# A change to a kernel

A Trainium2 kernel in raw Bass. Each change is traced through the code before it is run; then its result is given, and at the end why.

## The inputs

From the reference program:

~~~python
D_MODEL = 1024
BATCH = 1
SEQ = 256
DEPTH = 2
CHUNK = 64
PLE_DIM = 256
EPS = 1e-6
N_EVEN = (DEPTH + 1) // 2
N_ODD = DEPTH // 2
MIX_WIDTH = D_MODEL
A_HEADS = 8
A_HEAD_DIM = MIX_WIDTH // 2 // A_HEADS
A_WIDTH = A_HEADS * A_HEAD_DIM
GMLP_BLOCK = 128
B_WIDTH = MIX_WIDTH - A_WIDTH
CONV_W = 3
AB_IN = 2 * A_WIDTH + 3 * B_WIDTH
C_HEAD_DIM = 128
C_HEADS = D_MODEL // C_HEAD_DIM
C_WIDTH = C_HEADS * C_HEAD_DIM
D_FF = ((8 * D_MODEL // 3 + 127) // 128) * 128
N_EXPERTS = 8
TOP_K = 2
E_FF = 7 * D_MODEL // 2
kernel_name = "hybrid_gmlp_shortconv_hgrn2_moe_trunk"
_drawn_inputs = setup_inputs
def setup_inputs(seed: int = 0) -> dict:
    key = jax.random.key(seed)
    ks = iter(jax.random.split(key, 32))
    f32 = jnp.float32
    def nrm(shape, scale):
        return jax.random.normal(next(ks), shape, f32) * scale
    return {
        "x": nrm((BATCH, SEQ, D_MODEL), 1.0),
        "p": nrm((DEPTH, BATCH, SEQ, PLE_DIM), 1.0),
        "norm_g": 1.0 + nrm((DEPTH, 4, D_MODEL), 0.1),
        "w_in_ab": nrm((N_EVEN, D_MODEL, AB_IN), D_MODEL ** -0.5),
        "a_ln_g": 1.0 + nrm((N_EVEN, A_WIDTH), 0.1),
        "a_ln_b": nrm((N_EVEN, A_WIDTH), 0.1),
        "a_ws": nrm((N_EVEN, A_HEADS, GMLP_BLOCK, GMLP_BLOCK), GMLP_BLOCK ** -0.5),
        "a_bs": 1.0 + nrm((N_EVEN, A_HEADS, GMLP_BLOCK), 0.1),
        "b_conv": nrm((N_EVEN, CONV_W, B_WIDTH), CONV_W ** -0.5),
        "w_out_ab": nrm((N_EVEN, MIX_WIDTH, D_MODEL), MIX_WIDTH ** -0.5),
        "ffn_w_gu": nrm((N_EVEN, D_MODEL, 2 * D_FF), D_MODEL ** -0.5),
        "ffn_w_down": nrm((N_EVEN, D_FF, D_MODEL), D_FF ** -0.5),
        "w_in_c": nrm((N_ODD, D_MODEL, 4 * C_WIDTH), D_MODEL ** -0.5),
        "lb_param": nrm((DEPTH, C_WIDTH), 0.5),
        "c_onorm_g": 1.0 + nrm((N_ODD, C_WIDTH), 0.1),
        "w_out_c": nrm((N_ODD, C_WIDTH, D_MODEL), C_WIDTH ** -0.5),
        "w_router": nrm((N_ODD, D_MODEL, N_EXPERTS), D_MODEL ** -0.5),
        "b_router": nrm((N_ODD, N_EXPERTS), 0.01),
        "e_w_gu": nrm((N_ODD, N_EXPERTS, D_MODEL, 2 * E_FF), D_MODEL ** -0.5),
        "e_w_down": nrm((N_ODD, N_EXPERTS, E_FF, D_MODEL), E_FF ** -0.5),
        "ple_w_proj": nrm((DEPTH, PLE_DIM, D_MODEL), PLE_DIM ** -0.5),
        "ple_w_gate": nrm((DEPTH, D_MODEL, D_MODEL), D_MODEL ** -0.5),
    }
def setup_inputs(seed=0):
    import zlib
    import numpy as np
    out = dict(_drawn_inputs(seed))
    spreads = {}
    factors = {}
    for name, (base, spread) in spreads.items():
        noise = np.random.default_rng([zlib.crc32(name.encode()), seed]).standard_normal(out[name].shape)
        drawn = base * np.exp(spread * noise) if base else spread * noise
        out[name] = __import__('jax').numpy.asarray(drawn.astype(out[name].dtype))
    for name, factor in factors.items():
        out[name] = (out[name] * factor).astype(out[name].dtype)
    return out
~~~

## The kernel

This version passes the check below. Parts that the changes do not touch are left out, as marked.

~~~python
from contextlib import ExitStack
import concourse.bass as bass
from concourse import mybir
ALU = mybir.AluOpType
ACT = mybir.ActivationFunctionType
AXX = mybir.AxisListType.X
F32 = mybir.dt.float32
F32R = mybir.dt.float32r
BF16 = mybir.dt.bfloat16
I32 = mybir.dt.int32
U8 = mybir.dt.uint8
P = 128
RING = 6
# ... lines 14 to 16 left out
N = 512
EPS = 1e-6
V_N00, V_N02, V_N10, V_N12, V_LB0, V_LB1, V_ABS, V_CONV, V_ON, V_COLS = 0, 8, 16, 24, 32, 40, 48, 56, 68, 76
def trunk(nc, x_d, pT_d, columns_d, norm_g, w_in_ab, a_ln_g, a_ln_b, wsT_d, w_out_ab, ffn_w_gu,
# ... lines 21 to 26 left out
    FF = ffn_w_down.shape[1]
    FB = FF // 256
    E = e_w_down.shape[1]
    EF = e_w_down.shape[2]
    EU = EF // N
    ITEM = 6 * EU
    CAP = 96
    MAIN = 4 * CAP
    XTRA = T * P * 2 // (CAP + 1)
    assert 3 * CAP >= T * P
    ITEMS = E + XTRA
# ... lines 38 to 43 left out
    G_PLE0 = G_FFN + 3 * FB
    G_INC = G_PLE0 + 5
    G_OUTC = G_INC + 16
    G_MOE = G_OUTC + 4
    assert G_MOE % RING == 0 and ITEM % RING == 0 and G_MOE % RAW == 0
    with ExitStack() as ctx:
# ... lines 50 to 54 left out
        w_hi = sb("w_hi", [P, RING, GW], F32R)
        w_lo = sb("w_lo", [P, RING, GW], F32R)
# ... lines 57 to 63 left out
        he = sb("he", [P, MAIN])
        SC = sb("SC", [P, 9 * 1024 + 8])
        ident = sb("ident", [P, P])
        ident16 = sb("ident16", [P, P], BF16)
        ones = sb("ones", [P, P], BF16)
        before = sb("before", [P, P], BF16)
# ... lines 70 to 86 left out
        PS = ctx.enter_context(nc.psum_tensor("PS", [P, 8, N], F32))
# ... lines 88 to 103 left out
        PAIRS = (FB - 3) // 2 - 1
# ... lines 105 to 109 left out
        hh = junk[:, :].bitcast(F32)[:, N:2 * N]
        selT = junk[:, :].bitcast(F32).rearrange("p (t n) -> p t n", t=T)[:, :, MAIN:N]
# ... lines 112 to 152 left out
        raw_full = [(sem(f"raw_full{i}a"), sem(f"raw_full{i}b")) for i in range(RING)]
        hi_done, lo_done, used = sem("hi_done"), sem("lo_done"), sem("used")
# ... lines 155 to 173 left out
        silu_done, h_ready, cur_step = sem("silu_done"), sem("h_ready"), sem("cur_step")
        hT_psum, hT_act, hT_ready = sem("hT_psum"), sem("hT_act"), sem("hT_ready")
# ... lines 176 to 200 left out
        def raw_slot(g):
            return g % RAW if g < G_MOE else g % RING
# ... lines 203 to 205 left out
        def raw_count(g, turns):
            if g < G_MOE:
                return turns * (16 * RING // RAW) + 16 * (g // RAW + 1)
            return turns * 16 + 16 * ((g - G_MOE) // RING + 1 + (G_MOE // RAW if g % RING < RAW else 0))
# ... lines 210 to 233 left out
        def _(sp):
            def load(g, src, turns=0, first=False):
                back = RAW if g < G_MOE or first else RING
                for s in range(2):
                    part = slice(s * HW, (s + 1) * HW)
                    if g >= RAW:
                        free = lo_done if g < G_MOE or first else used
                        sp.wait_ge(free, turns * 2 * RING + (2 * (g - back) + s + 1))
# ... lines 242 to 261 left out
            with sp.Fori(0, (FB - 1) // 2) as it:
# ... lines 263 to 265 left out
            load_down(G_PLE0 - 1, FB - 1)
# ... lines 267 to 283 left out
            def unit_gu(g, e, u, turns, first=False):
                for q in range(4):
                    if first and q == RAW:
                        sp.wait_ge(o_ready, T)
                    src = e_w_gu[bass.ds(e, 1), bass.ds(u * 4 + q, 1), :, :]
                    load(g + q, src.rearrange("e g p n -> p (e g n)"), turns, first and q < RAW)
            def unit_down(g, e, u, turns):
                for j in range(2):
                    for s in range(2):
                        src = dn[bass.ds(e, 1), bass.ds(u * (N * D) + (2 * j + s) * P * D, P * D)]
                        sp.wait_ge(used, turns * 2 * RING + (2 * (g + j - RING) + s + 1))
                        sp.dma_start(raw_part(g + j, s), src.rearrange("e (p m) -> p (e m)", p=P)).then_inc(
                            raw_full[raw_slot(g + j)][s], 16)
            def load_item(i, e, following):
                with sp.Fori(0, EU - 1) as u:
                    unit_gu(G_MOE + 4, e, u + 1, i * EU + u)
                    unit_down(G_MOE + 8, e, u, i * EU + u)
                if following is not None:
                    unit_gu(G_MOE + ITEM - 2, following, 0, i * EU)
                    unit_down(G_MOE + ITEM + 2, e, EU - 1, i * EU)
                else:
                    unit_down(G_MOE + ITEM - 2, e, EU - 1, i * EU)
                    load_proj(1, G_MOE + ITEM, i * EU)
# ... lines 307 to 311 left out
            last_item = sp.value_load(itab[0:1, 0:1], min_val=E - 1, max_val=ITEMS - 1)
            with sp.If(last_item > E - 1):
                with sp.Fori(E - 1, last_item) as i:
# ... lines 315 to 317 left out
            e = sp.value_load(itab[0:1, bass.ds(last_item - (E - 2), 1)], min_val=0, max_val=E - 1)
            load_item(last_item, e, None)
            load_gate(1, G_MOE + 1, last_item * EU + EU)
# ... lines 321 to 327 left out
        def _(pool):
# ... lines 329 to 333 left out
            step(pool.memset(ident[:, :], 0.0))
            step(pool.affine_select(out=ident[:, :], in_=ident[:, :], compare_op=ALU.not_equal, fill=1.0, base=0,
# ... lines 336 to 403 left out
            last_item = pool.value_load(itab[0:1, 0:1], min_val=E - 1, max_val=ITEMS - 1)
            with pool.Fori(1, last_item) as i:
                fetch_rows(i)
                write_rows(i)
            write_rows(last_item)
            pool.wait_ge(rows_written, last_item * 16 + 16)
            pool.wait_ge(gat_done, last_item * 2 + 4)
# ... lines 411 to 413 left out
            pool.wait_ge(used, last_item * (EU * 2 * RING) + (2 * (G_MOE + ITEM - 4)))
# ... lines 415 to 419 left out
        def _(pe):
            def split_matmul(out, a_hi, a_lo, b_hi, b_lo, start, stop):
                pe.matmul(out, a_hi, b_hi, start=start, stop=False, skip_group_check=True)
                pe.matmul(out, a_lo, b_hi, start=False, stop=False, skip_group_check=True)
                return pe.matmul(out, a_hi, b_lo, start=False, stop=stop, skip_group_check=True)
            banks_of = ((0, 1), (2, 3), (4, 5), (6, 7), (4, 6), (5, 7), (4, 1), (5, 2))
            OUT, OUT_FINAL = 4, 6
            def part(g, s, t, pair, h, first, last):
                for j in (2 * s, 2 * s + 1):
                    r = slice(j * N, (j + 1) * N)
                    tok = slice(t * P, (t + 1) * P)
                    m = split_matmul(PS[:, banks_of[pair][t], :], xT_hi[:, HK * h + j, tok], xT_lo[:, HK * h + j, tok],
                                     w_hi[:, g % RING, r], w_lo[:, g % RING, r],
                                     first and j == 0, last and j == HK - 1)
                return m
            def half_granule(g, pair, h, first, last, turns=0):
                for s in range(2):
                    pe.wait_ge(lo_done, turns * 2 * RING + (2 * g + s + 1))
                    for t in range(T):
                        m = part(g, s, t, pair, h, first, last)
                    m.then_inc(used, 1)
            def seg(g, pair, h, t, first, last, ready=None, closing=False, turns=0):
                if ready is not None:
                    pe.wait_ge(xT_ready, 2 * (ready + t) + h + 1)
                for s in range(2):
                    if t == 0:
                        pe.wait_ge(lo_done, turns * 2 * RING + (2 * g + s + 1))
                    m = part(g, s, t, pair, h, first, last)
                    if t == T - 1:
                        m.then_inc(used, 1)
# ... lines 450 to 452 left out
            def tile_by_tile(granules, ready, turn=(), closing=False, turns=0):
                for t in range(T):
                    for g, pair, h, first, last in granules:
                        if g == granules[-1][0] and t < len(turn):
                            turn[t]()
                        seg(g, pair, h, t, first, last, ready, closing and last, turns)
            def turn_half(src, t, b, final=False):
                for j in range(HK):
                    kt = HK * b + j
                    m = pe.transpose(PS[:, tile_bank(t, final) + b, j * P:(j + 1) * P], src[:, t, kt * P:(kt + 1) * P],
                                     ident[:, :])
# ... lines 464 to 472 left out
            def warm(n):
                for _ in range(n):
                    pe.matmul(PS[:, 2, :], zeros[:, 0:P], zeros[:, :], start=True, stop=True, skip_group_check=True)
            def hold(n, bank):
                for _ in range(n):
                    pe.matmul(PS[:, bank, :], zeros[:, 0:P], zeros[:, :], start=False, stop=True, skip_group_check=True)
# ... lines 479 to 490 left out
            for k in range(HK):
                for t in range(T):
                    c = (k % 2) * SEQ + t * P
                    m = pe.transpose(PS[:, 2 + k // 2, c:c + P], xb[:, t, k * P:(k + 1) * P], ident[:, :])
# ... lines 495 to 498 left out
            for k in range(HK):
                for t in range(T):
                    c = (k % 2) * SEQ + t * P
                    m = pe.transpose(PS[:, 4 + k // 2, c:c + P], bg[:, t, k * P:(k + 1) * P], ident[:, :])
# ... lines 503 to 507 left out
            for h in range(AH):
                o = PS[:, 2 + h // 4, (h % 4) * P:(h % 4 + 1) * P].rearrange("p (t d) -> p t d", t=T)
                m = pe.matmul(o, wsT[:, h, :], vc[:, :, h * AD:(h + 1) * AD], start=True, stop=True,
                              skip_group_check=True)
# ... lines 512 to 516 left out
            for k in range(HK):
                for t in range(T):
                    c = (k % 2) * SEQ + t * P
                    m = pe.transpose(PS[:, k // 2, c:c + P], ya[:, t, k * P:(k + 1) * P], ident[:, :])
# ... lines 521 to 532 left out
            def ffn_turn(n, b):
                pe.wait_ge(h_ready, n)
                hv = hh.rearrange("p (t q r) -> p t r q", t=T, r=2)
                for r in range(2):
                    for t in range(T):
                        c = (r * T + t) * P
                        m = pe.transpose(PS[:, 2 * (b % 2), c:c + P], hv[:, t, r, :], ident[:, :])
                m.then_inc(hT_psum, 1)
            def down_part(g, r, c, t, start, stop, turned=hT_views):
                w = slice(r * D + c * N, r * D + (c + 1) * N)
                return split_matmul(PS[:, 4 + 2 * t + c, :], turned[0][:, r * T + t, :], turned[1][:, r * T + t, :],
                                    w_hi[:, g % RING, w], w_lo[:, g % RING, w], start, stop)
            def down_half(g, r, turns=0, first=False):
                pe.wait_ge(lo_done, turns * 2 * RING + (2 * g + r + 1))
                for c in range(2):
                    for t in range(T):
                        m = down_part(g, r, c, t, first and r == 0, False)
                m.then_inc(used, 1)
            def ffn_down(g, n, turns=0, first=False):
                pe.wait_ge(hT_ready, n)
                for r in range(2):
                    down_half(g, r, turns, first)
            def ffn_last(g, n):
                pe.wait_ge(hT_ready, n)
                pe.wait_ge(lo_done, 2 * g + 2)
                for t in range(T):
                    for c in range(2):
                        for r in range(2):
                            m = down_part(g, r, c, t, False, r == 1, hT_last)
                            if t == T - 1 and c == 1:
                                m.then_inc(used, 1)
# ... lines 564 to 591 left out
            pe.wait_ge(hT_ready, FB - 1)
            down_half(G_FFN + 13, 0, PAIRS)
            ffn_turn(FB, 4)
            down_half(G_FFN + 13, 1, PAIRS)
            ffn_last(G_PLE0 - 1, FB)
            def proj_half(layer, g, kk, turns=0, counts=(1, 1)):
                pe.wait_ge(lo_done, turns * 2 * RING + (2 * g + kk + 1))
                for c in range(2):
                    for t in range(T):
                        a_hi, a_lo = (v[:, kk * T + t, :] for v in pT_split[layer])
                        w = slice(kk * D + c * N, kk * D + (c + 1) * N)
                        m = split_matmul(PS[:, embed_banks[layer][2 * c + t], :], a_hi, a_lo,
                                         w_hi[:, g % RING, w], w_lo[:, g % RING, w], kk == 0, kk == 1)
                if counts[kk]:
                    m.then_inc(used, counts[kk])
# ... lines 607 to 620 left out
            def proj_part(n, s):
# ... lines 622 to 625 left out
                m.then_inc(used, 1)
            def proj_quarter(n, s, t):
# ... lines 628 to 631 left out
                if t == T - 1:
                    m.then_inc(used, 1)
            def turn_heads(src, signal):
                for hd in range(HEADS):
                    for t in range(T):
                        c = (hd % 2) * SEQ + t * P
                        m = pe.transpose(PS[:, 4 + hd // 2, c:c + P], src[:, t, hd * P:(hd + 1) * P], ident[:, :])
                    if hd % 2:
                        m.then_inc(signal, 1)
            def level(n):
                pe.wait_ge(qk_ready, n + 1)
                for hd in range(HEADS):
                    for t in range(T):
                        if n == 0:
                            for a in range(0, P, 32):
                                c = (hd * T + t) * 32
                                strip = slice(t * P + a, t * P + a + 32)
                                m = pe.matmul(PS[a:a + 32, 4, c:c + 32], kT[:, hd, strip], qT[:, hd, strip],
                                              start=True, stop=True, skip_group_check=True)
                        elif n == 7:
                            c = (hd % 4 * T + t) * (P // 2)
                            half = slice(t * P, t * P + P // 2)
                            m = pe.matmul(PS[0:P // 2, level_bank(7) + hd // 4, c:c + P // 2], kT[:, hd, half],
                                          qT[:, hd, t * P + P // 2:(t + 1) * P], start=True, stop=True,
                                          skip_group_check=True)
                        elif n == 6:
                            for m_ in range(2):
                                a = m_ * (P // 2)
                                c = (hd % 4 * T + t) * (P // 2) + m_ * 32
                                m = pe.matmul(PS[a:a + 32, level_bank(6) + hd // 4, c:c + 32],
                                              kT[:, hd, t * P + a:t * P + a + 32],
                                              qT[:, hd, t * P + a + 32:t * P + a + 64], start=True, stop=True,
                                              skip_group_check=True)
                        else:
                            w = 2 ** (n - 1)
                            for a in range(0, P, 32):
                                c = (hd % 4 * T + t) * (P // 2) + a // 2
                                strip = slice(t * P + a, t * P + a + 32)
                                m = pe.matmul(PS[a:a + 32, level_bank(n) + hd // 4, c:c + 16].rearrange(
# ... lines 671 to 673 left out
                                              start=True, stop=True, skip_group_check=True)
# ... lines 675 to 711 left out
            def weigh_values(t):
                pe.wait_ge(attn_ready, t + 1)
                for hd in range(HEADS):
                    o = PS[:, o_bank(t) + hd // 4, (hd % 4) * P:(hd % 4 + 1) * P]
                    m = pe.matmul(o, attn[:, hd, t, :], iv[:, t, hd * HD:(hd + 1) * HD], start=True, stop=(t == 0),
                                  skip_group_check=True)
                    if t == 1:
                        m = pe.matmul(o, attx[:, hd, :], iv[:, 0, hd * HD:(hd + 1) * HD], start=False, stop=True,
                                      skip_group_check=True)
# ... lines 721 to 725 left out
            for hd in range(HEADS):
                m = pe.matmul(PS[:, 6 + hd // 4, (hd % 4) * P:(hd % 4 + 1) * P], kT[:, hd, 0:P], qT[:, hd, P:SEQ],
                              start=True, stop=True, skip_group_check=True)
# ... lines 729 to 742 left out
            for t in range(T):
# ... lines 744 to 747 left out
                for k in range(KT):
# ... lines 749 to 752 left out
                    m = pe.matmul(PS[:, 0, t * E:(t + 1) * E], x_cols[:, t, k, :], wr[:, k, :],
                                  start=(k == 0), stop=(k == KT - 1), skip_group_check=True)
# ... lines 755 to 758 left out
            pe.matmul(PS[:, 1, 0:E], before[:, :], chosen[:, 0, :], start=True, stop=True, skip_group_check=True)
            pe.matmul(PS[:, 1, E:2 * E], before[:, :], chosen[:, 1, :], start=True, stop=False, skip_group_check=True)
            pe.matmul(PS[:, 1, E:2 * E], ones[:, :], chosen[:, 0, :], start=False, stop=True,
                      skip_group_check=True).then_inc(cnt_done, 1)
            pe.matmul(PS[:, 4, 0:E], ones[:, :], chosen[:, 0, :], start=True, stop=False, skip_group_check=True)
            pe.matmul(PS[:, 4, 0:E], ones[:, :], chosen[:, 1, :], start=False, stop=True,
                      skip_group_check=True).then_inc(total_done, 1)
            def gather(quarter):
                for k in (2 * quarter, 2 * quarter + 1):
                    for t in range(T):
                        m = pe.matmul(PS[:, GATHERED[quarter], (k % 2) * P:(k % 2) * P + CAP], xn[:, t, k * P:(k + 1) * P],
                                      sel[:, t, 0:CAP], start=(t == 0), stop=(t == T - 1), skip_group_check=True)
                m.then_inc(gat_done, 1)
            def turn_sel():
                for t in range(T):
                    m = pe.matmul(PS[0:CAP, 3, t * P:(t + 1) * P], sel16[:, t, 0:CAP], ident16[:, :], start=True, stop=True,
                                  skip_group_check=True)
                m.then_inc(tsel_psum, 1)
            def turn_xg(n):
                pe.wait_ge(x_rows, n * 16)
                for k in range(KT):
                    m = pe.transpose(PS[:, 6 + k // HK, (k % HK) * P:(k % HK) * P + CAP], xg_rows[0:CAP, k * P:(k + 1) * P],
                                     ident[0:CAP, 0:CAP])
                    if k % HK == HK - 1:
                        m.then_inc(gat_done, 1)
            def turn_rows():
                for t in range(T):
                    for a in range(2):
                        for c in range(0, CAP, 32):
                            m = pe.matmul(PS[c:c + 32, 3, 0:2], sel16[:, t, c:c + 32], pick[:, t, a, :],
                                          start=(t == 0 and a == 0), stop=(t == T - 1 and a == 1), skip_group_check=True)
                m.then_inc(rows_psum, 1)
            def strips(bank, tokens, w, start, stop):
                for k in range(CAP // 32):
                    pe.matmul(PS[CAP:P, bank, k * P:(k + 1) * P], tokens[k], w[:, MAIN:N], start=start and k == 0, stop=stop,
                              skip_group_check=True)
                    m = pe.matmul(PS[32 * k:32 * (k + 1), bank, 0:MAIN], tokens[k], w[:, 0:MAIN], start=start, stop=stop,
                                  skip_group_check=True)
                return m
            def landed(g, s, turns):
                pe.wait_ge(raw_full[raw_slot(g)][s], raw_count(g, turns))
            def unit_gu(g, turns, sides=(0, 1), quarters=False):
                for side in sides:
                    for k in range(KT):
                        h, j = k // HK, k % HK
                        if quarters and j % 2 == 0:
                            pe.wait_ge((xg_act, xg_ready)[j // 2], h + 1)
                        granule = g + 2 * side + h
                        if j % 2 == 0:
                            landed(granule, j // 2, turns)
                        m = strips(side, [xe[:, k, c:c + 32] for c in range(0, CAP, 32)],
# ... lines 810 to 822 stand in the diff
                    tokens = [he[:, b * P + a:b * P + a + 32] for a in range(0, CAP, 32)]
                else:
                    tokens = [he[:, k * P + CAP:(k + 1) * P] for k in range(3)]
                return strips(4 + c, tokens, raw_part(g + j, r)[:, c * N:(c + 1) * N], start, stop)
            def unit_down(g, n, turns, first=False):
                pe.wait_ge(hT_ready, n)
                for j in range(2):
                    for r in range(2):
                        landed(g + j, r, turns)
                        for c in range(2):
                            m = down_round(g, j, r, c, first and j == 0 and r == 0, True)
                        m.then_inc(used, 1)
            def last_down(g, n, turns):
                pe.wait_ge(hT_ready, n)
                for j, r, c in ((0, 0, 0), (0, 0, 1), (0, 1, 0), (0, 1, 1), (1, 0, 0), (1, 1, 0), (1, 0, 1), (1, 1, 1)):
                    if c == 0:
                        landed(g + j, r, turns)
                    m = down_round(g, j, r, c, False, j == 1 and r == 1)
                    if c == 1:
                        m.then_inc(used, 1)
                    elif j == 1 and r == 1:
                        m.then_inc(y_half, 1)
            def item(i, last, first=False):
# ... lines 846 to 863 stand in the diff
                    pe.wait_ge(go_act, i * EU + u)
# ... lines 865 to 871 stand in the diff
                    pe.wait_ge(selT_ready, 1)
                    last_down(G_MOE + ITEM - 2, i * EU + (FB + EU), i * EU)
            warm(3)
            pe.wait_ge(xn_ready, T)
            pe.wait_ge(sel_ready, 1)
            for quarter in range(4):
                gather(quarter)
            unit_gu(G_MOE, 0, (0,), True)
            pe.wait_ge(sel_ready, 2)
            turn_rows()
            unit_gu(G_MOE, 0, (1,))
            item(0, False, True)
            pe.wait_ge(table_ready, 1)
            last_item = pe.value_load(itab[0:1, 0:1], min_val=E - 1, max_val=ITEMS - 1)
            with pe.Fori(1, last_item) as i:
                item(i, False)
            item(last_item, True)
            def scatter(t, c):
                pe.matmul(PS[:, (4, 1)[t] + c, :], selT[0:CAP, t, :], ye[0:CAP, c * N:(c + 1) * N], start=True, stop=True,
                          skip_group_check=True).then_inc(sc_done, 1)
            for c in range(2):
                pe.wait_ge(ye_act, c + 1)
                pe.wait_ge(ye_rest, c + 1)
                scatter(0, c)
            proj_half(1, G_MOE, 1, 0, (0, 2))
            for c in range(2):
                scatter(1, c)
# ... lines 899 to 906 left out
        def _(act):
            def hi(g, turns=0):
                for s in range(2):
                    part = slice(s * HW, (s + 1) * HW)
                    if g >= RING:
                        act.wait_ge(used, turns * 2 * RING + (2 * (g - RING) + s + 1))
                    act.wait_ge(raw_full[raw_slot(g)][s], raw_count(g, turns))
                    act.activation(w_hi[:, g % RING, part], raw_part(g, s), ACT.Copy).then_inc(hi_done, 1)
            def product(g, turns=0):
                act.wait_ge(used, turns * 2 * RING + 2 * g)
# ... lines 917 to 919 left out
            def xT_half(t, n, v, b, final=False):
                act.wait_ge(xT_psum, 2 * T * n + 2 * t + b + 1)
                if v is None:
                    act.activation(xT_hi[:, HK * b:HK * (b + 1), t * P:(t + 1) * P],
                                   PS[:, tile_bank(t, final) + b, :].rearrange("p (k c) -> p k c", k=HK),
                                   ACT.Copy).then_inc(xT_act, 1)
                    return
                for j in range(HK):
                    kt, src = HK * b + j, PS[:, tile_bank(t, final) + b, j * P:(j + 1) * P]
                    m = act.activation(xT_hi[:, kt, t * P:(t + 1) * P], src, ACT.Copy,
# ... lines 930 to 953 left out
            act.activation(sg[:, 0:1], ones[:, 0:1], ACT.Copy)
# ... lines 955 to 962 left out
            for k in range(KT):
                m = act.activation(wr[:, k, :], wr[:, k, :], ACT.Copy, scale=vcol[:, V_N12 + k:V_N12 + k + 1])
# ... lines 965 to 972 left out
            by_tile(xb, PS[:, 2:4, :], ACT.Copy, 0, xb_ready)
            his(9, 12)
            product(G_AB + 8)
            by_tile(bg, PS[:, 6:8, :], ACT.Copy, 0, bg_ready)
            act.wait_ge(cT_psum, 1)
            act.activation(cT[:, :, 2:SEQ + 2], PS[:, 2:4, :].rearrange("p b (k s) -> p (b k) s", k=2),
                           ACT.Copy).then_inc(cT_ready, 1)
# ... lines 980 to 982 left out
            act.activation(xT_hi[:, HK:KT, :], ybT, ACT.Copy).then_inc(yb_act, 1)
# ... lines 984 to 987 left out
            act.activation(xT_hi[:, 0:HK, :], PS[:, 0:2, :].rearrange("p b (k s) -> p (b k) s", k=2),
                           ACT.Copy).then_inc(ya_act, 1)
# ... lines 990 to 1007 left out
            def hT(n, b):
                act.wait_ge(hT_psum, n)
                act.activation(hT_hi[:, :], PS[:, b, :], ACT.Copy).then_inc(hT_act, 1)
# ... lines 1011 to 1037 left out
            hT(FB - 1, 2)
            ffn_block(1, PAIRS)
            act.wait_ge(hT_psum, FB)
            act.activation(hT_last[0], PS[:, 0, :].rearrange("p (k c) -> p k c", k=HK), ACT.Copy).then_inc(hT_act, 1)
            def pT(n):
                act.wait_ge(p_full, 16 * n)
                act.activation(pT_split[n - 1][0], pT_in.rearrange("p (k c) -> p k c", c=P), ACT.Copy).then_inc(pT_act, 1)
# ... lines 1045 to 1074 left out
            by_tile(f_nat[:, :, 0:N], PS[:, 0:2, :], ACT.Copy, 2, f_evac)
            his(59, 61)
            product(G_INC + 4)
            by_tile(f_nat[:, :, N:D], PS[:, 2:4, :], ACT.Copy, 2, f_evac)
            his(61, 62)
            product(G_INC + 6)
            by_tile(q_nat[:, :, 0:N], PS[:, 0:2, :], ACT.Copy, 2, q_evac)
# ... lines 1082 to 1087 left out
            by_tile(q_nat[:, :, N:D], PS[:, 2:4, :], ACT.Copy, 2, q_evac)
# ... lines 1089 to 1095 left out
            by_tile(iv[:, :, 0:N], PS[:, 0:2, :], ACT.Copy, 2, i_evac)
            hi(67)
            product(G_INC + 12)
            by_tile(iv[:, :, N:D], PS[:, 2:4, :], ACT.Copy, 2, i_evac)
            act.wait_ge(at_done, 6)
            act.wait_ge(met, 1)
            for a in range(0, P, 32):
                c = a // 2
                m = act.activation(attn[a:a + 16, :, :, a + 16:a + 32].rearrange("p h t n -> p (h t) n"),
                                   PS[a:a + 16, level_bank(5):level_bank(5) + 2, :].rearrange(
                                       "p b (g n) -> p (b g) n", n=P // 2)[:, :, c:c + 16], ACT.Copy)
# ... lines 1107 to 1109 left out
            for a in range(0, P, P // 2):
                c = a // 2
                act.activation(attn[a:a + 32, :, :, a + 32:a + 64].rearrange("p h t n -> p (h t) n"),
                               PS[a:a + 32, level_bank(6):level_bank(6) + 2, :].rearrange(
                                   "p b (g n) -> p (b g) n", n=P // 2)[:, :, c:c + 32], ACT.Copy)
            act.wait_ge(at_done, 8)
            act.activation(attn[0:P // 2, :, :, P // 2:P].rearrange("p h t n -> p (h t) n"),
                           PS[0:P // 2, level_bank(7):level_bank(7) + 2, :].rearrange("p b (g n) -> p (b g) n", n=P // 2),
                           ACT.Copy).then_inc(attn_ready, 1)
# ... lines 1119 to 1138 left out
            def x_columns(t):
                act.wait_ge(xT_psum, 2 * T * 5 + 2 * t + 2)
                act.activation(x_cols[:, t, HK:KT, :],
                               PS[:, tile_bank(t, False) + 1, :].rearrange("p (k c) -> p k c", k=HK), ACT.Copy).then_inc(columns_by_act, 1)
            def scale_x(t):
                act.wait_ge(rstd_ready, 3 * T + t + 1)
                act.activation(xn[:, t, :], x[:, t, :], ACT.Copy, scale=rstd(3, t)).then_inc(xn_ready, 1)
            for c in range(2):
                act.wait_ge(y_half, Y_OUTC + c + 1)
                square_psum(0, c)
            square_half(0, 0)
            square_half(0, 1)
            x_columns(0)
            for c in range(2):
                product(G_OUTC + 2 + 2 * c)
                square_psum(1, c)
            scale_x(0)
            square_half(1, 0)
            square_half(1, 1)
            x_columns(1)
            scale_x(1)
            for quarter in (0, 2):
                act.wait_ge(gat_done, quarter + 1)
                for k in (2 * quarter, 2 * quarter + 1):
                    m = act.activation(xe[:, k, :], PS[:, GATHERED[quarter], (k % 2) * P:(k % 2) * P + CAP], ACT.Copy,
                                       scale=vcol[:, V_N12 + k:V_N12 + k + 1])
                m.then_inc(xg_act, 1)
            act.wait_ge(lg_max, 1)
            act.activation(rt[:, 2 * E:4 * E], rt[:, 4 * E:6 * E], ACT.Exp).then_inc(lg_exp, 1)
            def xg(n):
                act.wait_ge(gat_done, n * 2 + 1)
                for k in range(HK):
                    m = act.activation(xe[:, k, :], PS[:, 6, k * P:k * P + CAP], ACT.Copy,
                                       scale=vcol[:, V_N12 + k:V_N12 + k + 1])
# ... lines 1173 to 1181 stand in the diff
                    act.wait_ge(raw_full[j][s], raw_count(G_MOE + j, turns))
                    act.activation(w_hi[:, j, part], raw_part(G_MOE + j, s), ACT.Copy).then_inc(hi_done, 1)
            act.activation(wr[:, 0, 0:1], ones[:, 0:1], ACT.Silu)
            def output(g, turns):
                product(g, turns)
                halves = yo.rearrange("p (c n) -> p c n", c=2)
                act.activation(halves[0:CAP, :, 0:MAIN], PS[0:CAP, 4:6, 0:MAIN], ACT.Copy)
                for k in range(3):
                    m = act.activation(halves[32 * k:32 * (k + 1), :, MAIN:N], PS[CAP:P, 4:6, k * P:(k + 1) * P], ACT.Copy)
                m.then_inc(y_evac, 1)
            def item(i, last, first=False):
                product(G_MOE + 2, i * EU)
                unit_silu()
                if not first:
# ... lines 1196 to 1202 stand in the diff
                                   ACT.Copy).then_inc(selT_ready, 1)
                def unit(u, end):
                    product(G_MOE + 8, i * EU + u)
                    unit_silu()
                    if last and end is None:
                        pT(2)
                        hi_tail(0, i * EU + EU)
                    if end:
# ... lines 1211 to 1217 stand in the diff
                    act.wait_ge(rank_ready, 1)
                    act.wait_ge(y_loaded, 32)
                    for t in range(T):
                        act.activation(acc[:, t, :], acc[:, t, :], ACT.Copy, scale=by_rank[:, 0, t:t + 1]).then_inc(acc_scaled, 1)
                unit(EU - 2, None if last else True)
            item(0, False, True)
            act.wait_ge(table_ready, 1)
            last_item = act.value_load(itab[0:1, 0:1], min_val=E - 1, max_val=ITEMS - 1)
            with act.Fori(1, last_item) as i:
                item(i, False)
            item(last_item, True)
            ended = last_item * EU + EU
            for j in (1, 2, 3):
                hi_tail(j, ended)
            act.wait_ge(lo_done, 2 * G_MOE + 2)
            for c in range(2):
                if c == 0:
                    act.wait_ge(y_half, Y_MOE + 1)
                else:
                    product(G_MOE, ended)
                act.activation(ye[0:CAP, c * N:c * N + MAIN], PS[0:CAP, 4 + c, 0:MAIN], ACT.Copy).then_inc(ye_act, 1)
            def square_acc(t):
                for c in range(2):
                    act.wait_ge(acc_done, T + 2 * t + c + 1)
                    square_y(t, c, acc[:, t, c * N:(c + 1) * N])
            square_acc(0)
            hi_tail(4, ended)
# ... lines 1245 to 1257 left out
        def _(dve):
# ... lines 1259 to 1267 left out
            def lo_half(g, s, turns=0):
                part = slice(s * HW, (s + 1) * HW)
                dve.wait_ge(hi_done, turns * 2 * RING + (2 * g + s + 1))
                dve.tensor_tensor(w_lo[:, g % RING, part], raw_part(g, s), w_hi[:, g % RING, part].bitcast(F32),
# ... lines 1272 to 1314 left out
            def xT_half(t, n, v, b, final=False):
                dve.wait_ge(xT_act, 2 * T * (5 if final else n) + 2 * t + b + 1)
                if v is None:
# ... lines 1318 to 1358 left out
            emit(dve.tensor_copy(ident16[:, :], ident[:, :]))
# ... lines 1360 to 1380 left out
            dve.wait_ge(used, 2 * (G_AB + 6))
# ... lines 1382 to 1436 left out
            for c in range(2):
                dve.wait_ge(used, 2 * (G_OUT + 3 + c))
# ... lines 1439 to 1447 left out
            def hidden(n, b):
                dve.wait_ge(silu_done, n)
                for t in range(T):
                    cols = slice(t * 256, (t + 1) * 256)
                    m = dve.scalar_tensor_tensor(out=hh[:, cols], in0=PS[:, 2 * (b % 2) + t, 256:512], scalar=rstd(1, t),
                                                 in1=sg[:, cols], op0=ALU.mult, op1=ALU.mult)
                m.then_inc(h_ready, 1)
            def hT(n, b):
                dve.wait_ge(hT_act, n)
                dve.tensor_tensor(hT_lo[:, :], PS[:, b, :], hT_hi[:, :].bitcast(F32), ALU.subtract).then_inc(hT_ready, 1)
# ... lines 1458 to 1478 left out
            hT(FB - 1, 2)
            ffn_block(1, PAIRS)
            dve.wait_ge(hT_act, FB)
            dve.tensor_tensor(hT_last[1], PS[:, 0, :].rearrange("p (k c) -> p k c", k=HK), hT_last[0].bitcast(F32),
                              ALU.subtract).then_inc(hT_ready, 1)
# ... lines 1484 to 1504 left out
            dve.wait_ge(used, 2 * G_PLE0)
# ... lines 1506 to 1547 left out
            def meet_diagonal():
                for a in range(0, P, 32):
                    square = ident[a:a + 32, a:a + 32].unsqueeze(1).broadcast_to([32, T * HEADS, 32])
# ... lines 1551 to 1629 left out
            for c in range(2):
                dve.wait_ge(used, 2 * (G_OUTC + 2 + 2 * c))
# ... lines 1632 to 1678 left out
                                          vcol[:, V_N12 + k:V_N12 + k + 1], None, ALU.mult)
                m.then_inc(xg_ready, 1)
            emit(dve.tensor_copy(tab[0][:, :, 1:E + 1], slot.rearrange(tE, t=T)))
            emit(dve.memset(pick[:, :, 1, 1:2], 0.0))
            emit(dve.tensor_copy(pick[:, :, 0, 1:2], marks[:, 1:1 + T].unsqueeze(2)))
            rows, row_ranks = row[:, :, 1:E + 1], row_rank[:, :, 1:E + 1]
            emit(dve.tensor_scalar(row_ranks, rank.rearrange(tE, t=T), -2.0, float(SEQ), ALU.add, ALU.mult))
            step(dve.scalar_tensor_tensor(out=rows, in0=slot.rearrange(tE, t=T), scalar=-1.0,
                                          in1=marks[:, 1:1 + T].unsqueeze(2).broadcast_to([P, T, E]),
                                          op0=ALU.mult, op1=ALU.add))
            def select(col):
                dve.tensor_copy(pick[:, :, 0, 0:1], row[:, :, bass.ds(col, 1)])
                dve.tensor_copy(pick[:, :, 1, 0:1], row_rank[:, :, bass.ds(col, 1)])
                dve.tensor_copy(cur[:, 0, :].unsqueeze(2), tab[0][:, :, bass.ds(col, 1)]).then_inc(cur_step, 1)
            def compare():
                for t in range(T):
                    m = dve.tensor_scalar(sel16[:, t, 0:CAP], iota_c[:, 0:CAP], cur[:, 0, t:t + 1], None, ALU.is_equal)
                m.then_inc(sel_ready, 1)
            def xg(n):
                dve.wait_ge(gat_done, n * 2 + 2)
                for j in range(HK):
                    k = HK + j
                    m = dve.tensor_scalar(xe[:, k, :], PS[:, 7, j * P:j * P + CAP], vcol[:, V_N12 + k:V_N12 + k + 1], None,
                                          ALU.mult)
                m.then_inc(go_dve, 1)
            select(1)
            dve.wait_ge(cur_step, 1)
            compare()
# ... lines 1707 to 1712 stand in the diff
                    dve.wait_ge(hi_done, 2 * (G_MOE + j) + s + 1)
                    dve.tensor_tensor(w_lo[:, j, part], raw_part(G_MOE + j, s), w_hi[:, j, part].bitcast(F32),
                                      ALU.subtract).then_inc(lo_done, 1)
            def tables():
                dve.wait_ge(lg_exp, 1)
                step(dve.tensor_tensor(ex, ex, chosen, ALU.mult))
                step(dve.tensor_reduce(mx, ex.rearrange(tE, t=T), AXX, ALU.add))
                step(dve.reciprocal(mx, mx))
                step(dve.tensor_tensor(gates.rearrange(tE, t=T), ex.rearrange(tE, t=T), mx.unsqueeze(2).broadcast_to([P, T, E]),
                                       ALU.mult))
                step(dve.tensor_copy(tab[1][:, :, 1:E + 1], gates.rearrange(tE, t=T)))
                head = rt[:, 368:368 + 2 + XTRA]
                whiches = [rt[:, a:a + XTRA * E].rearrange("p (j e) -> p j e", j=XTRA) for a in (192, 128)]
                which = whiches[0]
                named = moved_at[:, 0:XTRA * E].rearrange("p (j e) -> p j e", j=XTRA)
                moved = moved_at[:, 0:XTRA * T * E].rearrange("p (j t e) -> p j t e", j=XTRA, t=T)
                ordinal = [rt[:, 112 + k * XTRA:112 + (k + 1) * XTRA] for k in range(2)]
                every = [P, XTRA, T, E]
                for k in range(2):
                    step(dve.tensor_tensor(pair, later, by_col(overs[k]), ALU.mult))
                    step(dve.tensor_reduce(places[k], pair, AXX, ALU.add))
                    step(dve.tensor_reduce(head[:, k:k + 1], overs[k], AXX, ALU.add))
                step(dve.tensor_scalar(places[1], places[1], head[:, 0:1], None, ALU.add))
                step(dve.tensor_scalar(head[:, 0:1], head[:, 0:1], head[:, 1:2], float(E - 1), ALU.add, ALU.add))
                emit(dve.memset(head[:, 1:2], float(E - 1)))
                for k in range(2):
                    step(dve.tensor_tensor(whiches[k], places[k].unsqueeze(1).broadcast_to([P, XTRA, E]),
# ... lines 1740 to 1760 left out
            def rank_gates(last_item):
                dve.wait_ge(rows_psum, last_item + 1)
                dve.wait_ge(dst_ready, last_item + 1)
                emit(dve.tensor_copy(cur[:, 0, :].unsqueeze(2), tab[1][:, :, bass.ds(last_item + 1, 1)]))
# ... lines 1765 to 1768 left out
                dve.sem_inc(rank_ready, 1)
            def add_rows():
                for t in range(T):
                    dve.wait_ge(acc_scaled, t + 1)
                    dve.scalar_tensor_tensor(out=acc[:, t, :], in0=xn[:, t, :], scalar=by_rank[:, 1, t:t + 1],
                                             in1=acc[:, t, :], op0=ALU.mult, op1=ALU.add).then_inc(acc_done, 1)
                dve.wait_ge(acc_done, T)
            def next_rows(i):
                dve.wait_ge(rows_psum, i + 1)
                dve.wait_ge(dst_ready, i + 1)
                dve.tensor_scalar(held[0:CAP, :], PS[0:CAP, 3, 0:1], marks[0:CAP, 3:4], None, ALU.add).then_inc(rows_held, 1)
                select(i + 2)
                dve.wait_ge(cur_step, i + 2)
                compare()
            def item(i, last):
                if not last:
                    dve.wait_ge(rows_psum, i + 2)
                    dve.tensor_copy(origin[0:CAP, :], PS[0:CAP, 3, 1:2]).then_inc(src_ready, 1)
                def unit(u, end):
                    unit_hidden(i * EU + u + (FB + 2))
                    if last and end is None:
                        pT(2)
                        lo_tail(0)
                    if end:
                        xg(i + 2)
                    else:
                        dve.sem_inc(go_dve, 1)
                    if end:
# ... lines 1797 to 1802 stand in the diff
                    unit(u, False)
                if last:
                    add_rows()
                unit(EU - 2, None if last else True)
# ... lines 1807 to 1822 stand in the diff
                lo_tail(j)
            dve.wait_ge(lo_done, 2 * G_MOE + 2)
            for c in range(2):
                if c == 0:
                    dve.wait_ge(y_half, Y_MOE + 1)
                else:
                    dve.wait_ge(used, ended * 2 * RING + 2 * G_MOE)
                for k in range(3):
                    m = dve.tensor_copy(ye[32 * k:32 * (k + 1), c * N + MAIN:(c + 1) * N], PS[CAP:P, 4 + c, k * P:(k + 1) * P])
                m.then_inc(ye_rest, 1)
            def add_acc(t):
                for c in range(2):
                    dve.wait_ge(sc_done, 2 * t + c + 1)
                    part = acc[:, t, c * N:(c + 1) * N]
                    dve.scalar_tensor_tensor(out=part, in0=PS[:, (4, 1)[t] + c, :], scalar=cur[:, 0, t:t + 1], in1=part,
                                             op0=ALU.mult, op1=ALU.add).then_inc(acc_done, 1)
            def weigh_acc(t):
                for c in range(2):
                    dve.wait_ge(acc_done, T + 2 * t + c + 1)
                    weigh_y(t, c, 5, acc[:, t, c * N:(c + 1) * N])
            add_acc(0)
            weigh_acc(0)
            stats_y(3, 0)
            add_y(4, 0)
            add_acc(1)
            xT(0, 6, None, True)
            weigh_acc(1)
            stats_y(3, 1)
# ... lines 1851 to 1897 left out
~~~

## The check

Each version is built for the chip and then run in the instruction-level simulator with its race detector on. The run must end, and the outputs must be finite and agree with the reference within bounds. A version can fail by a data race, a semaphore race, a deadlock, NaN or inf, wrong values, a read of memory that it has not written, or a refusal by the build. The simulator fills memory that was never written with NaN and refuses most reads of bytes that still belong to an earlier tile.

## Change 1, to the kernel above

~~~diff
--- before.py
+++ after.py
@@ -810,13 +810,6 @@
                                    raw_part(granule, j // 2)[:, j % 2 * N:(j % 2 + 1) * N], k == 0, k == KT - 1)
                         if j % 2:
                             m.then_inc(used, 1)
-            def unit_turn(n):
-                pe.wait_ge(h_ready, n)
-                for b in range(3):
-                    for a in range(0, P, 32):
-                        m = pe.matmul(PS[a:a + 32, 2, b * P:(b + 1) * P], hh[:, b * P + a:b * P + a + 32], ident[:, :],
-                                      start=True, stop=True, skip_group_check=True)
-                m.then_inc(hT_psum, 1)
             def down_round(g, j, r, c, start, stop):
                 b = 2 * j + r
                 if b < 3:
@@ -846,18 +839,19 @@
                 if first:
                     pe.wait_ge(silu_done, FB + 1)
                     unit_gu(G_MOE + 4, 0, (0,))
-                    unit_turn(FB + 1)
                 else:
+                    pe.wait_ge(h_ready, i * EU + (FB + 1))
                     unit_gu(G_MOE + 4, i * EU, (0,))
                 if last:
                     turn_sel()
                 else:
                     pe.wait_ge(sel_ready, i + 3)
                     turn_rows()
+                if first:
+                    pe.wait_ge(h_ready, FB + 1)
                 unit_gu(G_MOE + 4, i * EU, (1,))
                 pe.wait_ge(y_evac, i + 1)
                 unit_down(G_MOE + 8, i * EU + (FB + 1), i * EU, True)
-                unit_turn(i * EU + (FB + 2))
                 if not last:
                     turn_xg(i + 1)
                 with pe.Fori(1, EU - 1 if last else EU) as u:
@@ -865,7 +859,6 @@
                     pe.wait_ge(go_dve, i * EU + u)
                     unit_gu(G_MOE + 4, i * EU + u)
                     unit_down(G_MOE + 8, i * EU + u + (FB + 1), i * EU + u)
-                    unit_turn(i * EU + u + (FB + 2))
                 if last:
                     pe.wait_ge(pT_ready, 2)
                     proj_half(1, G_MOE, 0, 0, (0, 2))
@@ -1173,9 +1166,6 @@
                 m.then_inc(go_act, 1)
             def unit_silu():
                 act.activation(sg[:, 0:MAIN], PS[:, 0, 0:MAIN], ACT.Silu).then_inc(silu_done, 1)
-            def unit_hT(n):
-                act.wait_ge(hT_psum, n)
-                act.activation(he[:, :], PS[:, 2, 0:MAIN], ACT.Copy).then_inc(hT_ready, 1)
             def hi_tail(j, turns):
                 for s in range(2):
                     part = slice(s * HW, (s + 1) * HW)
@@ -1196,7 +1186,6 @@
                     act.sem_inc(go_act, 1)
                     act.wait_ge(rows_written, i * 16)
                 output(G_MOE + 4, i * EU)
-                unit_hT(i * EU + (FB + 1))
                 if last:
                     act.wait_ge(tsel_psum, 1)
                     act.activation(selT[0:CAP, :, :], PS[0:CAP, 3, 0:T * P].rearrange("p (t c) -> p t c", t=T),
@@ -1211,7 +1200,6 @@
                         xg(i + 2)
                     else:
                         act.sem_inc(go_act, 1)
-                    unit_hT(i * EU + u + (FB + 2))
                 with act.Fori(0, EU - 2) as u:
                     unit(u, False)
                 if last:
@@ -1707,6 +1695,15 @@
             def unit_hidden(n):
                 dve.wait_ge(silu_done, n)
                 dve.tensor_tensor(hh[:, 0:MAIN], sg[:, 0:MAIN], PS[:, 1, 0:MAIN], ALU.mult).then_inc(h_ready, 1)
+            def unit_turn(n, finished=None):
+                dve.wait_ge(h_ready, n)
+                if finished is not None:
+                    dve.wait_ge(used, finished)
+                for to in range(0, P, 32):
+                    for of in range(0, P, 32):
+                        m = dve.transpose(he[to:to + 32, :].rearrange("p (b c) -> p b c", c=P)[:, :, of:of + 32],
+                                          hh[of:of + 32, 0:MAIN].rearrange("p (b c) -> p b c", c=P)[:, :, to:to + 32])
+                m.then_inc(hT_ready, 1)
             def lo_tail(j):
                 for s in range(2):
                     part = slice(s * HW, (s + 1) * HW)
@@ -1797,6 +1794,7 @@
                         dve.wait_ge(rows_held, i + 1)
                         dve.wait_ge(rows_written, i * 16 + 16)
                         dve.tensor_copy(dst[0:CAP, :], held[0:CAP, :]).then_inc(dst_ready, 1)
+                    unit_turn(i * EU + u + (FB + 2), (i * EU + u) * (2 * RING) + 2 * (G_MOE + 10))
                 if last:
                     rank_gates(i)
                 with dve.Fori(0, EU - 2) as u:
@@ -1807,16 +1805,21 @@
                 if not last:
                     unit_hidden(i * EU + EU + (FB + 1))
                     dve.sem_inc(go_dve, 1)
+            def last_turn(i):
+                unit_turn(i * EU + (FB + 1), (i * EU - 1) * (2 * RING) + 2 * (G_MOE + 10))
             dve.wait_ge(used, 2 * (G_MOE + 4))
             unit_hidden(FB + 1)
             next_rows(0)
+            unit_turn(FB + 1)
             tables()
             item(0, False)
             dve.wait_ge(table_ready, 1)
             last_item = dve.value_load(itab[0:1, 0:1], min_val=E - 1, max_val=ITEMS - 1)
             with dve.Fori(1, last_item) as i:
                 next_rows(i)
+                last_turn(i)
                 item(i, False)
+            last_turn(last_item)
             item(last_item, True)
             ended = last_item * EU + EU
             for j in (1, 2, 3):
~~~

### Trace

1. Hunks in order.
- PE: `unit_turn` removed (wait `h_ready`, matmuls `hh` → bank 2, `hT_psum` increment).
- PE `item`: two turn calls removed, two `h_ready` waits added.
- PE loop: turn call removed.
- ACT: `unit_hT` and its two calls removed (wait `hT_psum`, write `he`, increment `hT_ready`).
- DVE: new `unit_turn`, waits `h_ready` and `used`, 16 transposes `hh` → `he`, increments `hT_ready`.
- DVE: call at the end of `unit`; `last_turn`; `unit_turn(FB + 1)` after `next_rows(0)`; `last_turn` before each later `item`.

2. Numbers. D_FF = 2816, FB = 11; EU = 3584/512 = 7; ITEM = 42; MAIN = 384; 2·RING = 12. Write G for G_MOE. `unit_gu(G + 4, t)` ends with `used` = 12t + 2G + 16 (gate side at + 12), `unit_down(G + 8, ·, t)` ends at 12t + 2G + 20 = 12t + 2(G + 10). That down consumes turn n = t + 12.

3. Layout and legality. Old: output partitions a..a+32, columns bP + c, held `hh[c, bP + a + m]`. New: `he[to + i, bP + of + j] = hh[of + j, bP + to + i]` for three 32×32 blocks per instruction, the same full transpose. The Trainium skill, "VectorE: DVE Perf Modes", states that DVE transposes 32×32 blocks into SBUF; both operands are fp32 SBUF, 32 partitions, starting at a quadrant. There is one SBUF input, so the two-input hang is not engaged. On differing input and output quadrants for a transpose the Trainium skill does not say; the passing `dve.tensor_copy(ye[32 * k:...], PS[CAP:P, ...])` is only a near case. All 16 (to, of) pairs cover `he` fully, and `unit_hidden` writes all of `hh[:, 0:MAIN]`.

4. `hT_ready` count. It stands at 11 after the dense FFN. DVE turns: 12 before item 0; `unit(u)` for u = 0..5 gives 7i + u + 13, up to 7i + 18; `last_turn(i + 1)` gives 7i + 19. Seven per item, in sequence. PE waits 7i + 12, then 7i + u + 12 for u = 1..6; the last item ends with `last_down` at 7i + 18, made by `unit(5, None)`. Counts agree. The increment moves from ACT to DVE; DVE already made the first eleven.

5. Write of `he` against PE's reads. Turn n must follow the down of turn n − 1. In `unit`: n = t + 13, `finished` = 12t + 2(G + 10), the end of down t, which consumes t + 12. `last_turn(i)`: n = 7i + 12, `finished` is the end of down 7i − 1. For i = 1: 72 + 2G + 20, the end of u = 6 of item 0. The first turn has no earlier expert reader. Closed by `dve.wait_ge(used, finished)`; the last matmul carries the increment and matmuls complete in program order ("TensorE: Matmul & The Clock Gate").

6. Deadlock? Turn 12: hidden 12, `next_rows(0)` (waits `rows_psum` 1, given before item 0), turn. PE `pe.wait_ge(h_ready, FB + 1)` passes. In `unit(u)`, `go_dve` is raised before the turn; PE runs gu t + 1, then waits turn t + 13, which needs down t, already issued. At u = 5 with `end`, `xg(i + 2)` needs `turn_xg(i + 1)`, issued before the loop; `rows_held` comes from `next_rows(i)`; `rows_written` was awaited there before. `last_turn(i)` follows `next_rows(i)`, which waits `rows_psum` ≥ i + 1, given in PE item i − 1; PE needs turn 7i + 12 only at its first down. `dst_ready` ≥ i + 1 was awaited in the same place before. Last item: `rank_gates` comes after `last_turn`; `add_rows` precedes `unit(5)` as before, and ACT no longer waits on PE's turn. No cycle appears.

7. Banks 0 and 1 after the removed waits. The old turn's `h_ready` wait covered the next gu. Item i > 0: gu 7i overwrites banks holding unit n = 7i + 12; `pe.wait_ge(h_ready, i * EU + (FB + 1))` covers bank 1, and bank 0 through `silu_done`. Item 0: `silu_done` 12 for bank 0, the new `h_ready` 12 for bank 1. Loop: `go_dve` ≥ 7i + u follows hidden 7i + u + 12 in DVE order, but `dve.sem_inc(go_dve, 1)` is a sequencer instruction, and "PSUM — Partial Sum Buffer" warns that such an increment does not signal completion. Does PE's gu t + 1 still follow the read of bank 1 by hidden t + 13?

8. Old order on PE: gu t, down t, `unit_turn(t + 13)` with `pe.wait_ge(h_ready, n)`, then gu t + 1. That wait ordered the bank 1 write after the completed hidden. New order: down t, `go_act`, `go_dve`, gu t + 1. Down t waited `hT_ready` t + 12, which covers only hidden t + 12. The new DVE `dve.wait_ge(h_ready, n)` stands after `dve.sem_inc(go_dve, 1)`, so it does not back that increment. With numbers: item 0, `unit(0, False)`: hidden 13 issued reading `PS[:, 1, 0:MAIN]`, bare increment to `go_dve` = 1, PE u = 1 runs `unit_gu(G + 4, 1)`, side 1 writing bank 1. No completion signal of hidden 13 reaches PE first. The eight rounds of side 0 give slack in time only.

9. Bank 0 likewise: `unit_silu()` then bare `act.sem_inc(go_act, 1)`. Here hidden 13 waits `silu_done` 13 before `go_dve` rises; if that wait holds the DVE sequencer, bank 0 is ordered. Bank 1 has no such wait. For u = 5 with `end`, `go_dve` rides on the last `xg` instruction; for the last item's u = 5 no gu follows. Every `unit(u, False)` has the gap.

10. `sg`: silu n + 1 waits `used` after the gate side of gu t + 1; it overwrites `sg` read by hidden t + 13. Earlier this ran through PE's `h_ready` wait and `unit_hT`. It now hangs on the same bare increment, a second unordered pair, reached even before the bank 1 write.

11. `hh`: the turn reads after `h_ready` ≥ n. The next hidden overwrites `hh` on the same engine; it waits `silu_done` n + 1, which follows gu t + 1 but not `hT_ready` n, so only DVE queue order separates the transposes' reads from that write. A possible report, weaker than step 8. `selT` occupies columns 384..512 of each 512 view, and `hh[:, 0:MAIN]` is 512..896 of `junk`: disjoint from 896..1024. `he` is declared separately.

12. Weighing. Counts, layout and liveness hold. The removed `pe.wait_ge(h_ready, n)` was replaced only at item starts; inside the loop hidden 13's reads of `sg` and bank 1 are ordered against ACT's next silu and PE's next gu only by `dve.sem_inc(go_dve, 1)`. This is met in item 0, u = 1, on every run. A build objection to the cross-quadrant three-block transpose is possible but not shown. The forecast is a data race.

Verdict before the run: it fails with a data race (chance of passing: 35 in 100).

### Result

The version failed with a data race.

~~~text
PsumBankConflict: PSUM bank conflict (core 0): PE WRITE(PS) and the earlier DVE READ(PS) both use PSUM bank 1, partitions 96-127, and nothing orders them: the earlier instruction is DVE instruction #532 and engine PE is only synchronized with DVE instructions through #531.
Prior Instruction I-7279 : DVE TensorTensor wait:S[silu_done]>=R[DVE_tmp_7276] out=[dt.float32@junk_set+512:[[1024, 128], [1, 384]]] in=[dt.float32@junk_set:[[1024, 128], [1, 384]], dt.float32@PS_set+512:[[4096, 128], [1, 384]]] op=AluOpType.mult  update:S[h_ready]++1
Current Instruction I-4291 :  PE Matmult wait:S[raw_full0a]>=R[PE_tmp_4288] out=[dt.float32@PS_set+393728:[[4096, 32], [1, 128]]] in=[dt.float32@raw_set+384:[[6144, 128], [1, 128]], dt.float32@gain_set:[[1024, 128], [1, 32]]] start_tensor_calc=True stop_tensor_calc=False tile_size=(128, 32) tile_position=(0, 96) 
~~~

## Trying a fix

Step 8 found it: DVE #532, the loop's hidden TensorTensor, reads bank 1; PE I-4291 writes bank 1 at partitions 96-127, covered only through #531. The PE loop needs `h_ready` beside `go_dve`. Step 11's `hh` reuse gets an `hT_ready` wait.

~~~diff
--- before.py
+++ after.py
@@ -858,4 +858,5 @@
                     pe.wait_ge(go_act, i * EU + u)
                     pe.wait_ge(go_dve, i * EU + u)
+                    pe.wait_ge(h_ready, i * EU + u + (FB + 1))
                     unit_gu(G_MOE + 4, i * EU + u)
                     unit_down(G_MOE + 8, i * EU + u + (FB + 1), i * EU + u)
@@ -1694,4 +1695,5 @@
             compare()
             def unit_hidden(n):
+                dve.wait_ge(hT_ready, n - 1)
                 dve.wait_ge(silu_done, n)
                 dve.tensor_tensor(hh[:, 0:MAIN], sg[:, 0:MAIN], PS[:, 1, 0:MAIN], ALU.mult).then_inc(h_ready, 1)
~~~

Before unit_gu(G_MOE + 4, t), PE waits for h_ready t + 12, the hidden multiply that last read bank 1 and `sg`; the next silu follows that gu through `used`. The hidden wait asks for turn n - 1, always earlier in the DVE queue, and 11 at the start, so neither wait closes a cycle. The block transposes' values and an ordering once carried by ACT's `hT_ready` remain the risks. Chance of passing: 80 in 100.

The patched version passed the check.

The run confirms that the two waits together remove the reported race and expose no second fault; the patched version was not run on a chip. The `h_ready` wait cures the reported pair. No run tested the `hT_ready` wait alone, so the need for it is not proven; it gives up any overlap of a turn's tail with the next hidden multiply. That `hT_ready` stands at 11 at the start rests partly on left-out lines.

## Why change 1 failed

The rule comes from the Trainium skill, "PSUM — Partial Sum Buffer": two engines in one bank and quadrant need a semaphore, and an increment signals completion when it is attached to the engine instruction or to a drain. Before the change, `pe.wait_ge(h_ready, n)` in PE's `unit_turn` protected bank 1.

On a chip. The hazard is real: an overlap raises `PSUM_COLLISION` and corrupts reads. Whether side 0's eight rounds hide it: not run.

The trace in hindsight. Step 8 decided it, naming the reported pair and the lost `h_ready` wait.

Step 10 is false in "after the gate side of gu t + 1" and "reached even before the bank 1 write". `product(G_MOE + 8, ...)` at turn t + 1 waits for `used` = 12(t + 1) + 2G + 16, the end of both sides, so the `sg` write comes after the bank 1 write.

Step 12's "item 0, u = 1" is likely, but the message names no trip. Step 4's first eleven increments rested partly on left-out lines.

Settled: the build accepts the cross-quadrant transpose (steps 3, 12), and the check accepts its values, which says nothing about the chip. The patched version orders both the `sg` pair and step 11's `hh` pair; no run reported either.

To carry over. When a block is moved off an engine, list the waits that leave with it and check, on every loop trip, which later PSUM or SBUF overwrite they also guarded. A bare `sem_inc` after the reading instruction does not replace a wait on an increment attached to that instruction.
